# A change to a kernel

A Trainium2 kernel in Tile for eight cores. Each change is traced through the code before it is run; then its result is given, and at the end why.

## The inputs

From the reference program:

~~~python
D_MODEL = 1024
BATCH = 1
SEQ = 256
DEPTH = 2
GRID_W = 64
CTX_LEN = 256
M_HEADS = 4
M_DQK = 128
M_DV = 256
M_CHUNK = 64
M_QK = M_HEADS * M_DQK
M_V = M_HEADS * M_DV
M_GATES = 2 * 2 * M_HEADS
A_HEADS = 8
A_KV_HEADS = 2
A_GROUP = A_HEADS // A_KV_HEADS
A_HD = 128
A_Q = A_HEADS * A_HD
A_KV = A_KV_HEADS * A_HD
Q_BLOCK = 128
ROPE_THETA = 10000.0
C_WIDTH = D_MODEL
CONV_K = 3
D_FF = 4 * D_MODEL
N_MOD = 6
EPS = 1e-6
COL_SIZES = (M_QK, M_QK, M_V, M_V, M_GATES, A_Q, A_KV, A_KV, C_WIDTH, C_WIDTH, C_WIDTH, D_MODEL, D_MODEL, D_MODEL)
IN_COLS = sum(COL_SIZES)
kernel_name = 'hybrid_mlstm_gqa_shortconv_prefix_block'
_drawn_inputs = setup_float32
def setup_float32(seed: int = 0) -> dict:
    key = jax.random.key(0)
    ks = jax.random.split(key, 24)
    nrm = jax.random.normal
    f32 = jnp.float32
    ib = 0.1 * nrm(ks[8], (DEPTH, 2, 1, M_HEADS), f32)
    fb = 3.0 + jnp.linspace(0.0, 3.0, M_HEADS, dtype=f32)[None, None, None, :] + 0.1 * nrm(ks[9], (DEPTH, 2, 1, M_HEADS), f32)
    return {
        'x': nrm(ks[0], (BATCH, SEQ, D_MODEL), f32),
        'c': nrm(ks[1], (BATCH, D_MODEL), f32),
        'ctx': nrm(ks[2], (BATCH, CTX_LEN, D_MODEL), f32),
        'c_ctx': nrm(ks[3], (D_MODEL,), f32),
        'w_ada': nrm(ks[4], (DEPTH, D_MODEL, N_MOD * D_MODEL), f32) * (0.5 * D_MODEL ** -0.5),
        'b_ada': 0.02 * nrm(ks[5], (DEPTH, N_MOD * D_MODEL), f32),
        'norm1': 1.0 + 0.05 * nrm(ks[6], (DEPTH, D_MODEL), f32),
        'norm2': 1.0 + 0.05 * nrm(ks[7], (DEPTH, D_MODEL), f32),
        'w_in': nrm(ks[10], (DEPTH, D_MODEL, IN_COLS), f32) * D_MODEL ** -0.5,
        'mlstm_gate_b': jnp.concatenate([ib, fb], axis=2),
        'mlstm_norm': 1.0 + 0.05 * nrm(ks[11], (DEPTH, M_V), f32),
        'q_norm': 1.0 + 0.05 * nrm(ks[12], (DEPTH, A_HD), f32),
        'k_norm': 1.0 + 0.05 * nrm(ks[13], (DEPTH, A_HD), f32),
        'conv_w': nrm(ks[14], (DEPTH, CONV_K, C_WIDTH), f32) * CONV_K ** -0.5,
        'w_proj_m': nrm(ks[15], (DEPTH, M_V, D_MODEL), f32) * M_V ** -0.5,
        'w_proj_a': nrm(ks[16], (DEPTH, A_Q, D_MODEL), f32) * A_Q ** -0.5,
        'w_proj_c': nrm(ks[17], (DEPTH, C_WIDTH, D_MODEL), f32) * C_WIDTH ** -0.5,
        'w_out': nrm(ks[18], (DEPTH, D_MODEL, D_MODEL), f32) * D_MODEL ** -0.5,
        'w_up': nrm(ks[19], (DEPTH, D_MODEL, D_FF), f32) * D_MODEL ** -0.5,
        'w_down': nrm(ks[20], (DEPTH, D_FF, D_MODEL), f32) * D_FF ** -0.5,
        'final_norm': 1.0 + 0.05 * nrm(ks[21], (D_MODEL,), f32),
    }
def setup_float32(seed=0):
    import zlib
    import numpy as np
    out = dict(_drawn_inputs(seed))
    spreads = {}
    factors = {'mlstm_norm': 8.0, 'q_norm': 8.0, 'k_norm': 8.0}
    for name, (base, spread) in spreads.items():
        noise = np.random.default_rng([zlib.crc32(name.encode()), seed]).standard_normal(out[name].shape)
        drawn = base * np.exp(spread * noise) if base else spread * noise
        out[name] = __import__('jax').numpy.asarray(drawn.astype(out[name].dtype))
    for name, factor in factors.items():
        out[name] = (out[name] * factor).astype(out[name].dtype)
    return out
def setup_inputs():
    return {k: jnp.asarray(v).astype(jnp.bfloat16) for k, v in setup_float32(0).items()}
~~~

## The kernel

This version passes the check below. Parts that the changes do not touch are left out, as marked.

~~~python
import numpy as np
import concourse.bass as bass
from concourse import mybir
BF = mybir.dt.bfloat16
F32 = mybir.dt.float32
I32 = mybir.dt.int32
AF = mybir.ActivationFunctionType
OP = mybir.AluOpType
AX = mybir.AxisListType
EPS = 1e-6
COL = dict(mq=0, mk=512, mv=1024, mo=2048, mg=3072, aq=3088, ak=4112, av=4368,
           u=4624, gb=5648, gc=6672, ga=7696, gB=8720, gC=9744)
GROUPS = [list(range(8))]
# ... lines 14 to 39 left out
class K:
# ... lines 41 to 62 left out
    def sb(self, shape, dt, name, tag=None, bufs=None):
        kw = {}
        if bufs:
            kw["bufs"] = bufs
        return self.pool.tile(shape, dt, name=name, tag=tag or name, **kw)
# ... lines 68 to 72 left out
    def rsqrt(self, src, shape, scale, name):
        v = self.nc.vector
        x = self.sb(shape, F32, name + "x", tag="nwx", bufs=2)
        y = self.sb(shape, F32, name + "y", tag="nwy", bufs=2)
        t = self.sb(shape, F32, name + "t", tag="nwt", bufs=2)
        v.tensor_scalar(x[:], src, scale, EPS, op0=OP.mult, op1=OP.add)
        v.tensor_scalar(t[:].bitcast(I32), x[:].bitcast(I32), 1, None, op0=OP.logical_shift_right)
        v.tensor_scalar(y[:].bitcast(I32), t[:].bitcast(I32), -1.0, MAGIC, op0=OP.mult, op1=OP.add)
        for _ in range(2):
            v.scalar_tensor_tensor(t[:], y[:], -0.5, y[:], op0=OP.mult, op1=OP.mult)
            v.tensor_tensor(t[:], t[:], x[:], op=OP.mult)
            v.scalar_tensor_tensor(y[:], t[:], 1.5, y[:], op0=OP.add, op1=OP.mult)
        return y
# ... lines 86 to 99 left out
        with tc.tile_pool(name="sb", bufs=1) as self.pool, \
# ... lines 101 to 111 left out
    def load_win(self, l, names, gate=None):
        nc, ins, wp, pid = self.nc, self.ins, self.wp, self.pid
        w = ins["w_in"]
        W = self.W
        def src(c0, off, n):
            return w[l, :, bass.ds(off + c0, n)].rearrange("(k p) c -> p k c", p=128)
        for nm in names:
            n = dict(mg=16, mv=256, mo=256, at=384).get(nm, 128)
            W[nm] = wp.tile([128, 8, n], BF, name=f"w{nm}{l}", tag="w" + nm)
            if nm == "mg":
                self.ld(W[nm][:], w[l, :, 3072:3088].rearrange("(k p) c -> p k c", p=128), gate)
            elif nm == "at":
                kv = (pid // 4) * 128
                for j, (sn, off) in enumerate((("aq", pid * 128), ("ak", kv), ("av", kv))):
                    self.ld(W["at"][:, :, j * 128:(j + 1) * 128], src(COL[sn], off, 128), gate)
            elif nm[0] == "m":
                self.ld(W[nm][:], src(COL[nm], self.head * n, n), gate)
            else:
                self.ld(W[nm][:], src(COL[nm], pid * 128, 128), gate)
    def load_post(self, l, names, gate=None):
        nc, ins, wp, pid = self.nc, self.ins, self.wp, self.pid
        W = self.W
        for nm in names:
            if nm[0] == "p":
                W[nm] = wp.tile([128, 8, 128], BF, name=f"w{nm}{l}", tag="w" + nm)
                src = ins["w_proj_" + nm[1]][l, :, bass.ds(pid * 128, 128)].rearrange("(k p) c -> p k c", p=128)
            elif nm == "out":
                W[nm] = wp.tile([128, 1024], BF, name=f"wout{l}", tag="wout")
                src = ins["w_out"][l, bass.ds(pid * 128, 128), :]
            elif nm == "up":
                W[nm] = wp.tile([128, 8, 512], BF, name=f"wup{l}", tag="wup")
                src = ins["w_up"][l, :, bass.ds(pid * 512, 512)].rearrange("(k p) c -> p k c", p=128)
            else:
                W[nm] = wp.tile([128, 4, 1024], BF, name=f"wdown{l}", tag="wdown")
                src = ins["w_down"][l, bass.ds(pid * 512, 512), :].rearrange("(j p) c -> p j c", p=128)
            self.ld(W[nm][:], src, gate)
    def load_ada(self, l, c0, n, parts, gate=None):
        o = 0
        for t in parts:
            m = t.shape[2]
            self.ld(t, self.ins["w_ada"][l, :, bass.ds(self.pid * n + (c0 + o), m)].rearrange("(k p) c -> p k c", p=128), gate)
            o += m
    def mods(self, parts, bias, dst):
        n = sum(t.shape[2] for t in parts) // 128
        pm = self.psum()
        i = 0
        for t in parts:
            for u in range(t.shape[2] // 128):
                for k in range(8):
                    self.mm(pm[:, i * 2:i * 2 + 2], t[:, k, u * 128:(u + 1) * 128], self.sc[:, k, :], k == 0, k == 7, pm)
                i += 1
        m = self.sb([128, n, 2], F32, f"mods{n}")
        self.last = self.nc.vector.tensor_tensor(m[:], pm[:, 0:2 * n].rearrange("p (a b) -> p a b", b=2), bias.unsqueeze(2).to_broadcast([128, n, 2]), op=OP.add)
        self.bcast(dst, m[:], "R p a b -> S p R a b")
        return m
    def body(self):
        tc, nc, ins, pid = self.tc, self.nc, self.ins, self.pid
        sb, psum = self.sb, self.psum
        from concourse.masks import make_identity
        q, g = nc.sync, nc.gpsimd
        self.W = {}
        ENG = mybir.EngineType
        crow = sb([16, 128], BF, "crow")
        rows = sb([128, 128], BF, "rows")
        xin = [sb([128, 2, 1024], BF, f"xin{s}", tag=("P", "rSI")[s]) for s in range(2)]
        adaA = self.wp.tile([128, 8, 256], BF, name="adaA", tag="wmo")
        gbt = sb([128, 2], BF, "gbt")
# ... lines 179 to 185 stand in the diff
        self.modB1 = sb([128, 8, 6, 2], F32, "modB1")
        self.G = {}
        rope_np, mask_np = _tables()
        rope_d = nc.inline_tensor(rope_np, name="rope_tab")
        mask_d = nc.inline_tensor(mask_np, name="mask_tab")
        self.rope = sb([128, 2, 2, 128], F32, "rope")
        maskf = sb([128, 512], F32, "maskf", tag="og")
# ... lines 193 to 195 left out
        self.ordered = True
        with tc.manual_schedule(engines={ENG.PE, ENG.Activation, ENG.DVE, ENG.SP, ENG.Pool}):
            q.dma_start(out=crow[0:8, :], in_=ins["c"][0, :].rearrange("(k p) -> k p", p=128))
            q.dma_start(out=crow[8:16, :], in_=ins["c_ctx"][:].rearrange("(k p) -> k p", p=128))
            q.dma_start(out=xin[0][:], in_=ins["x"][0].rearrange("(j p) f -> p j f", p=128))
            q.dma_start(out=xin[1][:], in_=ins["ctx"][0].rearrange("(j p) f -> p j f", p=128))
            self.load_ada(0, 0, 256, [adaA[:]])
# ... lines 203 to 210 left out
            with tc.collective(replica_groups=GROUPS, shared_outs=[self.modA[:]], sems=1) as cc:
                self.cc, self.sem_i = cc, 0
# ... lines 213 to 218 left out
                for j, nm in enumerate(("q_norm", "k_norm")):
                    g.dma_start(out=qkg_b[:, :, j, :], in_=ins[nm][:, :].partition_broadcast(128))
# ... lines 221 to 223 left out
                nc.scalar.activation(sct[:], pt[:, 0:16], AF.Tanh, scale=0.5)
# ... lines 225 to 228 left out
                nc.vector.scalar_tensor_tensor(sc[:].rearrange("p k s -> p s k"), sct[:].rearrange("p (s k) -> p s k", s=2), 1.0,
                                               cc_[:].rearrange("p (s k) -> p s k", s=2), op0=OP.add, op1=OP.mult)
# ... lines 231 to 234 left out
                hs = sb([128, 4], F32, "hs4")
# ... lines 236 to 280 left out
        for d in range(2):
            g.tensor_copy(self.sel[:, d:d + 1], identf[:, 32 * d:32 * d + 1])
            g.tensor_tensor(self.selb[:, d:d + 1], identf[:, 32 * d:32 * d + 1], identf[:, 64 + 32 * d:65 + 32 * d], op=OP.add)
            g.tensor_scalar(self.nsel[:, d, :], self.selb[:, d:d + 1].to_broadcast([128, 128]), -1.0, None, op0=OP.mult)
# ... lines 285 to 288 left out
        self.ordered = False
        sc1 = self.modcol(0, 1)
        G = sb([128, 8, 2], F32, "G00")
        nc.vector.scalar_tensor_tensor(G[:], sc1, 1.0, colA[:, 8:16].unsqueeze(2).to_broadcast([128, 8, 2]), op0=OP.add, op1=OP.mult)
        sh = self.modcol(0, 0)
        B0 = {}
        for s in range(2):
            B0["xn1_%d" % s] = sb([128, 8, 256], BF, f"xn1_{s}_0", tag=f"X{s}")
        for k in range(8):
            nc.scalar.activation(B0["xn1_1"][:, k, :], px[k][:, 256:512], AF.Identity, bias=sh[:, k, 1:2], scale=G[:, k, 1:2])
            nc.vector.tensor_scalar(B0["xn1_0"][:, k, :], px[k][:, 0:256], G[:, k, 0:1], sh[:, k, 0:1], op0=OP.mult, op1=OP.add)
        self.gb = sb([128, 2], F32, "gb")
        self.ngb = sb([128, 2], F32, "ngb")
        g.tensor_copy(self.gb[:], gbt[:])
# ... lines 303 to 305 left out
        def late_setup():
            pt2 = psum(BF)
            self.tr(pt2[:, 0:128], rows[:], ident[:], pt2)
            self.cols = cols = sb([128, 128], F32, "cols")
            nc.vector.tensor_copy(cols[:, 18:28], pt2[:, 16:26])
            nc.vector.tensor_copy(cols[:, 36:44], pt2[:, 26:34])
            nc.vector.tensor_copy(cols[:, 44:74], pt2[:, 34:64])
            pxt = psum(BF)
            for k in range(8):
                self.tr(pxt[:, k * 64:(k + 1) * 64], xrow[:, k * 128:(k + 1) * 128], ident[0:64, 0:64], pxt)
            self.xres = [sb([128, 8, 32], F32, f"xres{s}") for s in range(2)]
            for s in range(2):
                nc.vector.tensor_copy(self.xres[s][:], pxt[:, 0:512].rearrange("p (k s t) -> p k s t", k=8, s=2)[:, :, s, :])
        self.late_setup = late_setup
        for nm in ("yc", "ya", "ym"):
            B0[nm] = sb([128, 8, 512], BF, f"{nm}0", tag=nm)
        adaB = self.wp.tile([128, 8, 512], BF, name="adaB", tag="wup")
# ... lines 323 to 377 stand in the diff
                xb = sb([128, 8, 16], BF, "fxb", bufs=2)
                nc.vector.tensor_tensor(xb[:], xn[:], self.cols[:, 60:68].unsqueeze(2).to_broadcast([128, 8, 16]), op=OP.mult)
                self.bcast_ap(fin[s][:].rearrange("p k (r t) -> p k r t", r=8), fin[s], xb[:], "R p k t -> S p k R t")
                pf = psum(BF)
                for k in range(8):
                    self.tr(pf[:, k * 128:(k + 1) * 128], fin[s][:, k, :], self.ident[:], pf)
                fs = sb([128, 1024], BF, "fs", bufs=2)
                nc.scalar.copy(fs[:, 0:512], pf[:, 0:512])
# ... lines 386 to 408 stand in the diff
    def bcast_ap(self, dst_ap, dst, src, pat, kind="repeat"):
        cc = self.cc
        s = cc.sems[self.sem_i]
        self.sem_i += 1
        inc = cc.remote_dma_broadcast_einops(dst_ap, src, remote_sem=s, **{kind: pat})
        cc.wait_inc(s, inc, acquire=[dst_ap])
    def modcol(self, l, j):
        if l == 0 and j < 2:
            t, o = self.modA, j * 8
        elif l == 0:
            t, o = self.modB0, (j - 2) * 8
        else:
            t, o = self.modB1, j * 8
        return t[:].rearrange("p r u s -> p (r u) s")[:, o:o + 8, :]
    def make_G(self, l, which):
        j = 0 if which == 0 else 3
        g0 = (28 if which == 0 else 44) + l * 8
        G = self.sb([128, 8, 2], F32, f"G{l}{which}")
        self.nc.vector.scalar_tensor_tensor(G[:], self.modcol(l, j + 1), 1.0, self.cols[:, g0:g0 + 8].unsqueeze(2).to_broadcast([128, 8, 2]),
                                            op0=OP.add, op1=OP.mult)
        self.G[l, which] = G
    def stat(self, x, t):
        nc = self.nc
        sq = self.sb([128, 8, 32], BF, "sq", bufs=2)
        nc.scalar.activation(sq[:, :, 0:t], x[:], AF.Square)
# ... lines 434 to 436 left out
        return self.rsqrt_act(ps[:, 0:t], [128, t], 1.0 / 1024, "st")
    def norm_ag(self, s, x, l, which, t, dst, ms=None):
        nc, sb = self.nc, self.sb
        ms = s if ms is None else ms
        bc = lambda ap: ap[:, :, ms:ms + 1].to_broadcast([128, 8, t])
        xg = sb([128, 8, 32], F32, "nxg", bufs=2)
        nc.gpsimd.tensor_tensor(xg[:, :, 0:t], x[:], bc(self.G[l, which][:]), op=OP.mult)
        r = self.stat(x, t)
        nc.vector.tensor_tensor(xg[:, :, 0:t], xg[:, :, 0:t], r[:].unsqueeze(1).to_broadcast([128, 8, t]), op=OP.mult)
        xb = sb([128, 8, t], BF, "nxb", tag=f"nxb{t}", bufs=2)
        self.last_xn = nc.vector.tensor_tensor(xb[:], xg[:, :, 0:t], bc(self.modcol(l, 0 if which == 0 else 3)), op=OP.add)
        self.bcast_ap(dst[:].rearrange("p k (r t) -> p k r t", r=8), dst, xb[:], "R p k t -> S p k R t")
    def gains(self, l):
        sb, g = self.sb, self.nc.gpsimd
# ... lines 451 to 461 left out
    def mixers(self, l, B, hooks):
        nc, tc, sb, psum, W, mm = self.nc, self.tc, self.sb, self.psum, self.W, self.mm
        full = l == 0
        ns = 2 if full else 1
        n = ns * 256
        xl, xc = B["xn1_0"], B["xn1_1"]
        seg = (xc, xl)
        v, a_, g = nc.vector, nc.scalar, nc.gpsimd
        v2 = lambda ap: ap.rearrange("p (s t) -> p s t", s=2)
        st = {}
        xo = sb([128, 8, 2, 128], BF, f"xo{l}", tag="xo")
        SI = sb([128, 2, 512], F32, f"rSI{l}", tag="rSI")
        SP, IT = SI[:, 0, :], SI[:, 1, :]
# ... lines 475 to 483 left out
        if not full:
            g.memset(ssq[:], 1.0)
        def own():
            self.last_xo = v.tensor_copy(xo[:, :, 0, :], xl[:, :, bass.ds(self.half * 128, 128)])
            if not full:
                hooks["own"]()
            if full:
                v.tensor_copy(xo[:, :, 1, :], xc[:, :, bass.ds(self.half * 128, 128)])
        def gates(i):
            if "wg" not in st:
                st["wg"] = 1
                wv = W["mg"][:].rearrange("p k (d t h) -> p k t d h", d=2, t=2)
                v.tensor_copy(wgx[:].rearrange("p k (t d m) -> p k t d m", t=2, d=2)[:, :, :, :, 0:1], wv[:, :, :, :, bass.ds(self.head, 1)])
            pg = psum()
            for k in range(8):
                mm(pg[:, 0:256], wgx[:, k, :], seg[i][:, k, :], k == 0, k == 7, pg)
            o = i * 256
            a_.activation(SP[0:1, o:o + 256], pg[64:65, 0:256], AF.Softplus, bias=self.ngb[64:65, l:l + 1], scale=-1.0)
            a_.activation(SP[32:33, o:o + 256], pg[96:97, 0:256][:, ::-1], AF.Softplus, bias=self.ngb[96:97, l:l + 1], scale=-1.0)
            v.tensor_scalar(IT[0:1, o:o + 256], pg[0:1, 0:256], self.gb[0:1, l:l + 1], None, op0=OP.add)
# ... lines 504 to 510 stand in the diff
            TA = self.TA
            a_.copy(TA[0:1, :], A[0:1, :])
            a_.copy(v2(TA[32:33, :]), v2(A[32:33, :])[:, :, ::-1])
            g.tensor_tensor(TA[64:65, :], A[0:1, :], TA[0:1, :], op=OP.subtract)
            g.tensor_tensor(v2(TA[96:97, :]), v2(A[32:33, :])[:, :, ::-1], v2(TA[32:33, :]), op=OP.subtract)
            v.tensor_tensor_scan(Q[:, 0, :], A[:], A[:], 0.0, op0=OP.max, op1=OP.max)
            v.tensor_tensor(Q[:, 1, :], NB[:], Q[:, 0, :], op=OP.subtract)
# ... lines 518 to 522 left out
            st.update(OWN=OWN)
# ... lines 524 to 527 left out
        def mk(i):
            pk = psum()
            for k in range(8):
                mm(pk[:, 0:256], W["mk"][:, k, :], seg[i][:, k, :], k == 0, k == 7, pk)
            a_.copy(kT[:, i * 256:(i + 1) * 256], pk[:, 0:256])
        def mq():
            pq = psum()
            for k in range(8):
                mm(pq[:, 0:128 * ns], W["mq"][:, k, :], xo[:, k, 0:ns, :], k == 0, k == 7, pq)
            a_.activation(qT[:, 0:ns, :], pq[:, 0:128 * ns].rearrange("p (s t) -> p s t", t=128), AF.Copy, scale=128.0 ** -0.5)
        def mv(i):
            pv = psum()
            for j in range(2):
                for k in range(8):
                    mm(pv[:, j * 256:(j + 1) * 256], seg[i][:, k, j * 128:(j + 1) * 128], W["mv"][:, k, :], k == 0, k == 7, pv)
            (a_.copy if i else v.tensor_copy)(VA[:, 2 * i:2 * i + 2, 0:256], pv[:].rearrange("p (j c) -> p j c", j=2))
# ... lines 544 to 546 left out
        def at(s):
            junk = sb([128, 128], F32, "junk")
            pa = []
            c0 = 0 if (full or s == 0) else 128
# ... lines 551 to 563 left out
            for j2 in range(2):
                for j in range(c0 // 128, 2):
                    src, r = pa[j2][:, j * 128:(j + 1) * 128], ra[:, 2 * j2 + j:2 * j2 + j + 1]
# ... lines 567 to 570 left out
            if s == 0:
                XA = sb([128, 2, 2, 128], F32, "XA")
                XB = sb([128, 2, 2, 128], F32, "XB")
                f = lambda ap: ap.rearrange("p a b (x h f) -> p (a b x) h f", x=2, h=2)
                g.tensor_tensor(f(XB[:])[:, :, 0, :], f(XN[:])[:, :, 1, :], f(self.GS[:])[:, :, 0, :], op=OP.mult)
                v.tensor_tensor(f(XB[:])[:, :, 1, :], f(XN[:])[:, :, 0, :], f(self.GS[:])[:, :, 1, :], op=OP.mult)
                v.tensor_tensor(XA[:], XN[:], self.GC[:], op=OP.mult)
                v.tensor_tensor(QK[:, 0:2], XA[:], XB[:], op=OP.add)
        def at_t():
            pt = psum(BF)
            for i in range(4):
                for j in range(2):
                    if j == 0 and not full and i >= 2:
                        continue
                    self.tr(pt[:, (j * 4 + i) * 128:(j * 4 + i + 1) * 128], QK[:, i, j, :], self.ident[:], pt)
            nq = 4 if full else 2
            v.tensor_copy(qkT[:, 0, 0:nq, :], pt[:, 0:128 * nq].rearrange("p (i t) -> p i t", t=128))
            a_.copy(qkT[:, 1], pt[:, 512:1024].rearrange("p (i t) -> p i t", t=128))
        def conv_mm():
            pgc, pu, pgb = psum(), psum(), psum()
            for nm, p in (("gc", pgc), ("u", pu), ("gb", pgb)):
                for i in range(ns):
                    for k in range(8):
                        mm(p[:, i * 256:(i + 1) * 256], W[nm][:, k, :], (xl, xc)[i][:, k, :], k == 0, k == 7, p)
            sv2 = lambda p: p[:, 0:n].rearrange("p (s t) -> p s t", t=256)
            gcs = sb([128, 2, 256], F32, "gcs")
            a_.copy(gcs[:, 0:ns, :], sv2(pgc))
            cu = self.keep([128, 2, 258], F32, "cu")
            if l == 0:
                g.memset(cu[:], 0.0)
            v.tensor_tensor(cu[:, 0:ns, 1:257], sv2(pu), gcs[:, 0:ns, :], op=OP.mult)
            cw = lambda kk: self.cols[:, 68 + 3 * l + kk:69 + 3 * l + kk]
            ct = sb([128, 2, 256], F32, "ctmp")
            a_.activation(ct[:, 0:ns, :], cu[:, 0:ns, 1:257], AF.Copy, scale=cw(1))
            v.scalar_tensor_tensor(ct[:, 0:ns, :], cu[:, 0:ns, 0:256], cw(0), ct[:, 0:ns, :], op0=OP.mult, op1=OP.add)
# ... lines 606 to 612 stand in the diff
            mx = sb([128, 4], F32, "mx")
            den = sb([128, 4], F32, "den")
            kTf = qkT[:, 1].rearrange("p i t -> p (i t)")
            for i in range(4 if full else 2):
                s0, nk = (0, 512) if i < 2 else (256, 256)
                if i == 3:
                    off = 256
# ... lines 620 to 624 left out
                v.tensor_reduce(mx[:, i:i + 1], pv_, axis=AX.X, op=OP.max)
                v.tensor_scalar(mx[:, i:i + 1], mx[:, i:i + 1], -sc, None, op0=OP.mult)
                a_.activation(P[:, i, 0:nk], pv_, AF.Exp, bias=mx[:, i:i + 1], scale=sc, accum_out=den[:, i:i + 1])
            v.reciprocal(den[:, 0:2 * ns], den[:, 0:2 * ns])
            for i in range(4 if full else 2):
                nk = 512 if i < 2 else 256
                v.tensor_scalar(P[:, i, 0:nk], P[:, i, 0:nk], den[:, i:i + 1], None, op0=OP.mult)
        PT = sb([128, 4, 256], BF, "PT")
        PTc = sb([128, 2, 256], BF, "PTc")
        def p_t():
            p = psum(BF)
            for i in range(2):
                for kt in range(4):
                    self.tr(p[:, kt * 256 + i * 128:kt * 256 + (i + 1) * 128], P[:, i, kt * 128:(kt + 1) * 128], self.ident[:], p)
            v.tensor_copy(PT[:].rearrange("p k q -> p (k q)"), p[:])
            if full:
                p = psum(BF)
                for i in range(2):
                    for kt in range(2):
                        self.tr(p[:, kt * 256 + i * 128:kt * 256 + (i + 1) * 128], P[:, 2 + i, kt * 128:(kt + 1) * 128], self.ident[:], p)
                a_.copy(PTc[:].rearrange("p k q -> p (k q)"), p[:, 0:512])
        def pv_mm():
# ... lines 647 to 649 left out
            if full:
                for kt in range(2):
                    mm(py[:, 256:512], vA[:, 2 + kt, :], PTc[:, kt, :], kt == 0, kt == 1, py)
            ya = sb([128, 512], BF, "ya_s")
            a_.copy(ya[:, 0:n], py[:, 0:n])
            self.bcast(B["ya"], ya[:, 0:n], "R p f -> S p R f")
        og = sb([128, 2, 256], F32, "og")
        def mo():
            po = psum()
            for i in range(ns):
                for k in range(8):
                    mm(po[:, i * 256:(i + 1) * 256], xo[:, k, i, :], W["mo"][:, k, :], k == 0, k == 7, po)
            a_.activation(og[:, 0:ns, :], po[:, 0:n].rearrange("p (s t) -> p s t", t=256), AF.Tanh, scale=0.5)
            g.tensor_scalar(og[:, 0:ns, :], og[:, 0:ns, :], 0.5, 0.5, op0=OP.mult, op1=OP.add)
            g.tensor_tensor(og[:, 0:ns, :], og[:, 0:ns, :], self.mgain[:, l:l + 1, :].to_broadcast([128, ns, 256]), op=OP.mult)
        flo = sb([128, 2, 2], F32, "flo")
        def columns():
            pc = psum()
# ... lines 668 to 672 left out
        def s_mm():
# ... lines 674 to 681 left out
            else:
                for i in range(4):
                    mm(pS[:, i * 128:(i + 1) * 128], kT[:, i * 128:(i + 1) * 128], qT[:, 0, :], True, True, pS)
                st["S"] = ((pS, 512),)
        E = [sb([128, 768], BF, f"E{d}") for d in range(2)]
        def weights(d):
# ... lines 688 to 690 left out
            def blk(p, c0, w, i):
                mm(p[:, c0:c0 + w], TA[:, i * 128:(i + 1) * 128], self.selb[:, d:d + 1].to_broadcast([128, w]), False, False, p)
            if full:
# ... lines 694 to 700 left out
                mm(pR2[:, 0:256], on, TM[:, 1:2, :].to_broadcast([128, 2, 128]), True, False, pR2)
# ... lines 702 to 704 left out
                R = (pR, pR2)
            else:
                mm(pR[:], on, TM[:, 1:2, :].to_broadcast([128, 4, 128]), True, False, pR)
# ... lines 708 to 710 left out
                R = (pR,)
            c = 0
            for (S, w), p in zip(st["S"], R):
                a_.activation(E[d][:, c:c + w], p[:, 0:w], AF.Exp)
                v.tensor_tensor(E[d][:, c:c + w], S[:, 0:w], E[d][:, c:c + w], op=OP.mult)
                c += w
        dn = sb([128, 2, 2], F32, "dn")
        HM = sb([128, 2, 256], F32, "HM")
        hs = sb([128, 2], F32, "hs")
        YM = sb([128, 2, 256], BF, "YM")
        num = {}
        def num_mm(d, s):
            p = psum()
            if s == 0:
                bl = ((128, 0), (256, 1), (512, 2), (640, 3)) if full else ((0, 0), (128, 1), (256, 2), (384, 3))
            else:
                bl = ((0, 0), (384, 1))
# ... lines 728 to 746 stand in the diff
                for dv in range(2):
                    c0 = (dv * ns + s) * 128
                    self.tr(pt[:, c0:c0 + 128], YM[:, s, dv * 128:(dv + 1) * 128], self.ident[:], pt)
            yms = sb([128, 512], BF, "ym_s")
            self.last_ym = a_.copy(yms[:, 0:n], pt[:, 0:n])
            self.bcast(B["ym"], yms[:, 0:n], "R p f -> S p R f")
        self.th = sb([128, 3, 512], F32, "th")
        def branch(b):
            nm = ("gC", "gB", "ga")[b]
            p = psum()
            for i in range(ns):
                for k in range(8):
                    mm(p[:, i * 256:(i + 1) * 256], W[nm][:, k, :], (xl, xc)[i][:, k, :], k == 0, k == 7, p)
            a_.activation(self.th[:, b, 0:n], p[:, 0:n], AF.Tanh, scale=0.5)
        hook = lambda nm: hooks.get(nm, lambda: None)()
        if full:
            gates(0), gates(1)
            own()
            chain()
            self.gains(0)
            mk(0), mk(1), mq()
            mv(0), mv(1)
            at(0)
# ... lines 770 to 784 stand in the diff
            hook("ym")
# ... lines 786 to 797 stand in the diff
            columns(), s_mm(), weights(0), weights(1)
            at_t()
# ... lines 800 to 813 stand in the diff
        T = 256 if full else 128
        t = T // 8
        def cols(ap, s):
            if full:
                return ap[:, s * 256:(s + 1) * 256]
            return ap.rearrange("p (r q t) -> p r q t", r=8, q=2)[:, :, s, :]
        def ymk(s, h, dv):
            if full:
                y = B["ym"][:].rearrange("p r (v s t) -> p r v s t", v=2, s=2)
                return y[:, 2 * h:2 * h + 2, dv, s, :]
            y = B["ym"][:].rearrange("p r (v a q t) -> p r v a q t", v=2, a=4, q=2)
            return y[:, 2 * h:2 * h + 2, dv, :, s, :]
        newx = {}
        xin = {}
        xres = self.xres
        ms = (lambda s: s) if full else (lambda s: 0)
        def stage1(s):
            acc = []
            for b, nm in enumerate(("yc", "ya", "ym")):
                p = psum()
                for k in range(8):
                    rhs = ymk(s, k // 2, k % 2) if nm == "ym" else cols(B[nm][:, k, :], s)
                    o = p[:, 0:T] if full or nm == "ym" else p[:, 0:T]
                    mm(o, W["p" + nm[1]][:, k, :], rhs, k == 0, k == 7, p)
                m = sb([128, 256], F32, f"mg{b}", bufs=2)
                th = cols(self.th[:, b, :] if full else self.th[:, b, 0:256], s)
                mv = m[:, 0:T] if full else m[:, 0:T].rearrange("p (r t) -> p r t", r=8)
                pv = p[:, 0:T] if full else p[:, 0:T].rearrange("p (r t) -> p r t", r=8)
                v.scalar_tensor_tensor(mv, th, 1.0, pv, op0=OP.add, op1=OP.mult)
                acc.append(m)
            g.tensor_tensor(acc[0][:, 0:T], acc[0][:, 0:T], acc[1][:, 0:T], op=OP.add)
            mb = sb([128, 256], BF, "mb", bufs=2)
            v.tensor_tensor(mb[:, 0:T], acc[0][:, 0:T], acc[2][:, 0:T], op=OP.add)
            self.partial(s, lambda ct: [(W["out"][:, ct * 128:(ct + 1) * 128], mb[:, 0:T])], B["ra%d" % s], T)
        def resid(s, r, x, j, half, nm):
            p = psum()
# ... lines 850 to 856 stand in the diff
            return xn
        def stage2(s):
# ... lines 859 to 866 stand in the diff
                    j = jj * 2 + j2
                    for k in range(8):
                        mm(p[:, j2 * T:(j2 + 1) * T], W["up"][:, k, j * 128:(j + 1) * 128], B["xn2_%d" % s][:, k, :], k == 0, k == 7, p)
                rl = sb([128, 512], F32, f"rl{jj}", tag=("XN", "QK")[jj])
# ... lines 871 to 889 stand in the diff
        for c2 in range(4):
            p = psum()
            for c in range(2):
                ct = c2 * 2 + c
                ops = f(ct)
                for i, (w, x) in enumerate(ops):
                    mm(p[:, c * T:(c + 1) * T], w, x, i == 0, i == len(ops) - 1, p)
            e = nc.scalar.copy if c2 % 2 else nc.vector.tensor_copy
            self.last_snd = e(snd[:, c2 * 2:c2 * 2 + 2, 0:T], p[:, 0:2 * T].rearrange("p (c t) -> p c t", c=2))
        src = snd[:, :, 0:T].rearrange("p c (r t) -> p c r t", r=8)
        self.bcast(dst, src, "R p c S t -> S p R c t", "rearrange")
~~~

## The check

Each version is built for the chip and then run in the instruction-level simulator with its race detector on. The run must end, and the outputs must be finite and agree with the reference within bounds. A version can fail by a data race, a semaphore race, a deadlock, NaN or inf, wrong values, a read of memory that it has not written, or a refusal by the build. The simulator fills memory that was never written with NaN and refuses most reads of bytes that still belong to an earlier tile. Tile gives a tile its slot at its first write; tiles of one tag take their slots in the order in which the code first writes them, while other ready work may be reordered; a deadlock over slots is found when the kernel is built. The race detector takes semaphore waits and drains, with what follows from them, as order. Queue order serves between TensorE's matmuls and transposes, except in the row-tile case below; on another engine it does not order a compute instruction's write after an earlier compute instruction's read, whatever the distance. It also counts as data races, when nothing orders them, two engines on one PSUM bank and 32-partition quadrant, reads included; two matmuls from different row tiles of one tiling mode into one bank and quadrant; and two Pool instructions in which different Q7 cores both read or both write the same 16 partitions, the cores being counted from each operand's start partition. A wait on an engine's compute instruction covers its earlier compute instructions. Most reads of SBUF or PSUM bytes last written under another tensor's name are refused, padding included.

## Change 1, to the kernel above

~~~diff
--- before.py
+++ after.py
@@ -179,7 +179,7 @@
         self.ident = ident = sb([128, 128], BF, "ident")
         identf = sb([128, 128], F32, "identf")
         self.ones = sb([128, 128], BF, "ones")
-        self.onef = sb([128, 512], F32, "onef")
+        self.onef = sb([128, 1], F32, "onef")
         self.eps = sb([128, 1], F32, "eps")
         self.modA = sb([128, 8, 2, 2], F32, "modA")
         self.modB0 = sb([128, 8, 4, 2], F32, "modB0")
@@ -323,55 +323,79 @@
         self.load_ada(0, 2048, 512, [adaB[:]])
         with tc.collective(replica_groups=GROUPS, shared_outs=[B0[nm][:] for nm in ("yc", "ya", "ym")] + [self.modB0[:], self.modB1[:]], sems=5) as cc:
             self.cc, self.sem_i = cc, 0
-            def modb0():
-                self.mods([adaB[:]], self.cols[:, 18:22], self.modB0)
-                self.make_G(0, 1)
-                W0 = self.W
-                ada1 = [self.wp.tile([128, 8, c], BF, name=f"ada1{t}", tag=t) for t, c in (("wmv", 256), ("wat", 384), ("wmk", 128))]
-                parts = [t[:] for t in ada1]
-                self.load_ada(1, 0, 768, parts)
-                swap(lambda: self.load_win(1, ("u", "gc", "gb")))
-                self.load_post(0, ("up",))
-                self.mods(parts, self.cols[:, 22:28], self.modB1)
-                self.make_G(1, 0)
-                self.make_G(1, 1)
-                swap(lambda: self.load_win(1, ("mg",)))
-            self.load_post(0, ("pc", "pa", "out", "pm", "down"))
             W1 = {}
             def swap(f):
                 W0, self.W = self.W, W1
                 f()
                 self.W = W0
-            self.mixers(0, B0, {"late": late_setup, "mod": modb0,
-                                "ym": lambda: swap(lambda: self.load_win(1, ("mq", "mo"), self.last_ym))})
+            def modb0():
+                self.mods([adaB[:]], self.cols[:, 18:22], self.modB0)
+                self.make_G(0, 1)
+                self.load_post(0, ("up",))
+                self.mods(parts, self.cols[:, 22:28], self.modB1)
+                self.make_G(1, 0)
+                self.make_G(1, 1)
+            def late():
+                late_setup()
+                ada1 = [self.wp.tile([128, 8, c], BF, name=f"ada1{t}", tag=t) for t, c in (("wmv", 256), ("wat", 384), ("wmk", 128))]
+                parts.extend(t[:] for t in ada1)
+                self.load_ada(1, 0, 768, parts)
+                swap(lambda: self.load_win(1, ("u", "gc", "gb", "mg")))
+            parts = []
+            self.load_post(0, ("pc", "pa", "out", "pm", "down"))
+            for _ in self.mixers(0, B0, {"late": late, "mod": modb0,
+                                "ym": lambda: swap(lambda: self.load_win(1, ("mq", "mo"), self.last_ym))}):
+                pass
         B0.update(C0 := self.ybufs(0))
-        def hook0(i, s):
-            if i == 0:
-                swap(lambda: self.load_win(1, (("at",), ("mk", "mv"))[s], self.last_snd))
-            if i == 1:
-                swap(lambda: self.load_win(1, (("gC",), ("gB", "ga"))[s], self.last_xn))
-        with tc.collective(replica_groups=GROUPS, shared_outs=[t[:] for t in C0.values()], sems=6) as cc:
+        B1 = {"xn1_%d" % s: sb([128, 8, 256], BF, f"xn1_{s}_1") for s in range(2)}
+        PE = mybir.EngineType.PE
+        with tc.collective(replica_groups=GROUPS, shared_outs=[t[:] for t in C0.values()] + [t[:] for t in B1.values()], sems=8) as cc:
             self.cc, self.sem_i = cc, 0
             self.gains(1)
             self.act_table(AF.Sqrt, self.th[:, 2, 0:1])
-            self.post(0, B0, hook0)
-        self.W = W1
-        B1 = self.xbufs(1)
-        with tc.collective(replica_groups=GROUPS, shared_outs=[t[:] for t in B1.values()], sems=5) as cc:
+            s1, s2, up, down, fin = self.post(0, B0)
+            xn = [None, None]
+            with tc.manual_schedule(engines={PE}):
+                self.ordered = True
+                s1(0), s1(1)
+                s2(0)
+                s2(1)
+                swap(lambda: self.load_win(1, ("at", "mk", "mv"), self.last_xn))
+                up(0), down(0)
+                swap(lambda: self.load_win(1, ("gC", "gB", "ga"), self.last_snd))
+                up(1)
+                xn[0] = fin(0)
+                self.norm_ag(0, xn[0], 1, 0, 32, B1["xn1_0"])
+                down(1)
+                self.ordered = False
+            def ctx():
+                xn[1] = fin(1)
+                self.norm_ag(1, xn[1], 1, 0, 32, B1["xn1_1"])
+            self.W = W1
+            self.xres = xn
+            l1 = self.mixers(1, B1, {"ctx": ctx, "own": lambda: self.load_post(1, ("pc", "pa", "pm", "out", "up", "down"), self.last_xo)})
+            next(l1)
+        for nm in ("yc", "ya", "ym"):
+            B1[nm] = sb([128, 8, 256], BF, f"{nm}1", tag=nm)
+        with tc.collective(replica_groups=GROUPS, shared_outs=[B1[nm][:] for nm in ("yc", "ya", "ym")], sems=3) as cc:
             self.cc, self.sem_i = cc, 0
-            for s in range(2):
-                self.norm_ag(s, self.xres[s], 1, 0, 32, B1["xn1_%d" % s])
-            self.mixers(1, B1, {"own": lambda: self.load_post(1, ("pc", "pa", "pm", "out", "up", "down"), self.last_xo)})
+            next(l1, None)
         B1.update(C1 := self.ybufs(1))
         with tc.collective(replica_groups=GROUPS, shared_outs=[t[:] for t in C1.values()], sems=6) as cc:
             self.cc, self.sem_i = cc, 0
             self.act_table(AF.Sqrt, self.th[:, 2, 0:1])
-            self.post(1, B1)
+            s1, s2, up, down, fin = self.post(1, B1)
+            xf = [None, None]
+            for f in (s1, s2, up, down):
+                for s in range(2):
+                    f(s)
+            for s in range(2):
+                xf[s] = fin(s)
         fin = [sb([128, 8, 128], BF, f"fin{s}", tag=("yc", "ya")[s]) for s in range(2)]
         with tc.collective(replica_groups=GROUPS, shared_outs=[f[:] for f in fin], sems=2) as cc:
             self.cc, self.sem_i = cc, 0
             for s in range(2):
-                x = self.xres1[s]
+                x = xf[s]
                 r = self.stat(x, 16)
                 xn = sb([128, 8, 16], F32, "fxn", bufs=2)
                 nc.vector.tensor_tensor(xn[:], x[:], r[:].unsqueeze(1).to_broadcast([128, 8, 16]), op=OP.mult)
@@ -386,23 +410,14 @@
                 nc.vector.tensor_copy(fs[:, 512:1024], pf[:, 512:1024])
                 ov = self.outs[0][0, :, :].rearrange("(r q t) f -> q r t f", r=8, q=2, t=16)
                 nc.sync.dma_start(out=ov[s], in_=fs[:])
-    def xbufs(self, l):
-        sb = self.sb
-        n = 512 if l == 0 else 256
-        B = {}
-        for s in range(2):
-            B["xn1_%d" % s] = sb([128, 8, 256], BF, f"xn1_{s}_{l}", tag=f"X{s}")
-        for nm in ("yc", "ya", "ym"):
-            B[nm] = sb([128, 8, n], BF, f"{nm}{l}", tag=nm)
-        return B
     def ybufs(self, l):
         sb = self.sb
         T = 256 if l == 0 else 128
         B = {}
         for s in range(2):
             B["ra%d" % s] = sb([128, 8, 8, T // 8], BF, f"ra{s}_{l}", tag=f"X{s}")
-            B["xn2_%d" % s] = sb([128, 8, T], BF, f"xn2_{s}_{l}", tag=("P", "rQ")[s])
-            B["rb%d" % s] = sb([128, 8, 8, T // 8], BF, f"rb{s}_{l}", tag=("xo", "rSI")[s])
+            B["xn2_%d" % s] = sb([128, 8, T], BF, f"xn2_{s}_{l}", tag=("P", "rSI")[s])
+            B["rb%d" % s] = sb([128, 8, 8, T // 8], BF, f"rb{s}_{l}", tag=("xo", "rQ")[s])
         return B
     def bcast(self, dst, src, pat, kind="repeat"):
         return self.bcast_ap(dst[:], dst, src, pat, kind)
@@ -504,7 +519,7 @@
             v.tensor_scalar(IT[32:33, o:o + 256], pg[32:33, 0:256][:, ::-1], self.gb[32:33, l:l + 1], None, op0=OP.add)
         def chain():
             NB = sb([128, 512], F32, "rNB")
-            v.tensor_tensor_scan(NB[:], self.onef[:], SP[:], 0.0, op0=OP.mult, op1=OP.add)
+            v.tensor_tensor_scan(NB[:], self.onef[:].to_broadcast([128, 512]), SP[:], 0.0, op0=OP.mult, op1=OP.add)
             A = sb([128, 512], F32, "rA")
             v.tensor_tensor(A[:], IT[:], NB[:], op=OP.add)
             Q = sb([128, 2, 512], F32, f"rQ{l}", tag="rQ")
@@ -606,7 +621,9 @@
             v.scalar_tensor_tensor(ct[:, 0:ns, :], cu[:, 0:ns, 2:258], cw(2), ct[:, 0:ns, :], op0=OP.mult, op1=OP.add)
             yc = sb([128, 512], BF, "yc_s")
             v.tensor_tensor(yc[:, 0:n].rearrange("p (s t) -> p s t", t=256), ct[:, 0:ns, :], sv2(pgb), op=OP.mult)
-            self.bcast(B["yc"], yc[:, 0:n], "R p f -> S p R f")
+            st["yc"] = yc
+        def conv_out():
+            self.bcast(B["yc"], st["yc"][:, 0:n], "R p f -> S p R f")
         sc = 128.0 ** -0.5
         P = sb([128, 4, 512], BF, f"P{l}", tag="P")
         def scores():
@@ -728,19 +745,22 @@
             for b, (c0, i) in enumerate(bl):
                 mm(p[:, 0:257], E[d][:, c0:c0 + 128], VA[:, i, :], b == 0, b == len(bl) - 1, p)
             num[d, s] = p
-        def combine(s):
-            for d in range(2):
-                v.tensor_scalar(dn[:, s, d:d + 1], num[d, s][:, 256:257], 0.0, None, op0=OP.add)
-            dd = dn[:, s, :]
+        def combine():
+            for s in range(ns):
+                for d in range(2):
+                    v.tensor_copy(dn[:, s, d:d + 1], num[d, s][:, 256:257])
+            dd = dn[:, 0:ns, :]
             v.scalar_tensor_tensor(dd, dd, -1.0, dd, op0=OP.mult, op1=OP.max)
-            v.tensor_tensor(dd, dd, flo[:, :, s], op=OP.max)
+            v.tensor_tensor(dd, dd, flo[:, :, 0:ns].rearrange("p d s -> p s d"), op=OP.max)
             v.reciprocal(dd, dd)
-            a_.activation(HM[:, s, :], num[0, s][:, 0:256], AF.Copy, scale=dn[:, s, 0:1])
-            v.scalar_tensor_tensor(HM[:, s, :], num[1, s][:, 0:256], dn[:, s, 1:2], HM[:, s, :], op0=OP.mult, op1=OP.add)
-            hj = sb([128, 256], F32, "hj")
-            a_.activation(hj[:], HM[:, s, :], AF.Square, accum_out=hs[:, s:s + 1])
-            rh = self.rsqrt(hs[:, s:s + 1], [128, 1], 1.0 / 256, "rh")
-            v.scalar_tensor_tensor(YM[:, s, :], HM[:, s, :], rh[:], og[:, s, :], op0=OP.mult, op1=OP.mult)
+            for s in range(ns):
+                a_.activation(HM[:, s, :], num[0, s][:, 0:256], AF.Copy, scale=dn[:, s, 0:1])
+                v.scalar_tensor_tensor(HM[:, s, :], num[1, s][:, 0:256], dn[:, s, 1:2], HM[:, s, :], op0=OP.mult, op1=OP.add)
+                hj = sb([128, 256], F32, "hj")
+                a_.activation(hj[:], HM[:, s, :], AF.Square, accum_out=hs[:, s:s + 1])
+            rh = self.rsqrt(hs[:, 0:ns], [128, ns], 1.0 / 256, "rh")
+            for s in range(ns):
+                v.scalar_tensor_tensor(YM[:, s, :], HM[:, s, :], rh[:, s:s + 1], og[:, s, :], op0=OP.mult, op1=OP.mult)
         def ym_out():
             pt = psum(BF)
             for s in range(ns):
@@ -770,15 +790,13 @@
             columns(), s_mm(), weights(0), weights(1)
             at(1)
             hook("late")
-            conv_mm()
+            conv_mm(), conv_out()
             at_t()
             num_mm(0, 0), num_mm(1, 0)
-            mo()
-            combine(0)
             scores()
             num_mm(0, 1), num_mm(1, 1)
-            hook("mod")
-            combine(1)
+            mo()
+            combine()
             p_t()
             pv_mm()
             ym_out()
@@ -786,12 +804,20 @@
             branch(0)
             branch(1)
             branch(2)
+            hook("mod")
         else:
-            own()
-            conv_mm()
+            with tc.manual_schedule(engines={mybir.EngineType.PE}):
+                self.ordered = True
+                own()
+                conv_mm()
+                gates(0)
+                hooks["ctx"]()
+                self.ordered = False
+            yield
+            conv_out()
             at(0)
+            mk(0), mq()
             gates(1), mk(1), mv(1)
-            gates(0), mk(0), mq()
             chain()
             mv(0)
             at(1)
@@ -800,14 +826,14 @@
             mo()
             scores()
             num_mm(0, 0), num_mm(1, 0)
-            combine(0)
+            combine()
             p_t()
             pv_mm()
             ym_out()
             branch(0)
             branch(1)
             branch(2)
-    def post(self, l, B, hook=None):
+    def post(self, l, B):
         nc, sb, psum, W, mm = self.nc, self.sb, self.psum, self.W, self.mm
         v, a_, g = nc.vector, nc.scalar, nc.gpsimd
         full = l == 0
@@ -850,7 +876,7 @@
             for k in range(8):
                 mm(p[:, 0:T], self.ident[:], r[:, k].rearrange("p c t -> p (c t)"), k == 0, k == 7, p)
             gt = self.modcol(l, j)[:, :, ms(s):ms(s) + 1].to_broadcast([128, 8, t])
-            xn = sb([128, 8, t], F32, f"{nm}{s}_{l}")
+            xn = sb([128, 8, t], F32, f"{nm}{s}_{l}", tag=f"{nm}{s}" if nm == "xm" else f"xres{s}")
             pv = p[:, 0:T].rearrange("p (c t) -> p c t", c=8)
             v.scalar_tensor_tensor(xn[:], pv, half, gt, op0=OP.mult, op1=OP.mult)
             v.tensor_tensor(xn[:], xn[:], x, op=OP.add)
@@ -859,8 +885,9 @@
             x = xres[s][:] if full else xres[0][:].rearrange("p c (q t) -> p c q t", q=2)[:, :, s, :]
             newx[s] = resid(s, B["ra%d" % s], x, 2, 0.5, "xm")
             self.norm_ag(s, newx[s], l, 1, t, B["xn2_%d" % s], ms(s))
-        def stage3(s):
-            h = sb([128, 4, 256], BF, f"hh{s}", tag=("XA", "XB")[s])
+        hh = {}
+        def up(s):
+            h = hh[s] = sb([128, 4, 256], BF, f"hh{s}", tag=("XA", "XB")[s])
             for jj in range(2):
                 p = psum()
                 for j2 in range(2):
@@ -871,19 +898,11 @@
                 a_.activation(rl[:, 0:2 * T], p[:, 0:2 * T], AF.Relu)
                 v.tensor_tensor(h[:, jj * 2:jj * 2 + 2, 0:T], p[:, 0:2 * T].rearrange("p (j t) -> p j t", j=2),
                                 rl[:, 0:2 * T].rearrange("p (j t) -> p j t", j=2), op=OP.mult)
-            self.partial(s, lambda ct: [(W["down"][:, j, ct * 128:(ct + 1) * 128], h[:, j, 0:T]) for j in range(4)], B["rb%d" % s], T)
-        def stage4(s):
-            nx = resid(s, B["rb%d" % s], newx[s][:], 5, 1.0, "xf")
-            xin[s] = nx
-        for i, st in enumerate((stage1, stage2, stage3, stage4)):
-            for s in range(2):
-                st(s)
-                if hook:
-                    hook(i, s)
-        if full:
-            self.xres = [xin[0], xin[1]]
-        else:
-            self.xres1 = [xin[0], xin[1]]
+        def down(s):
+            self.partial(s, lambda ct: [(W["down"][:, j, ct * 128:(ct + 1) * 128], hh[s][:, j, 0:T]) for j in range(4)], B["rb%d" % s], T)
+        def fin(s):
+            return resid(s, B["rb%d" % s], newx[s][:], 5, 1.0, "xf")
+        return stage1, stage2, up, down, fin
     def partial(self, s, f, dst, T):
         nc, sb, psum, mm = self.nc, self.sb, self.psum, self.mm
         snd = sb([128, 8, 256], BF, "snd", bufs=2)
~~~

### Trace

1. Hunks in order.
 - `onef` shrinks from [128,512] to [128,1] F32.
 - `modb0` is split. `late` now holds the ada1 loads (tags wmv, wat, wmk) and the layer-1 `u, gc, gb, mg` loads; "mod" keeps the mods arithmetic and the `up` load.
 - The layer-0 post collective goes from 6 to 8 semaphores and gains B1 `xn1_0`/`xn1_1` under tags of their own. Post is called piece by piece under a PE manual schedule.
 - `mixers` becomes a generator. Its layer-1 first part (`own`, `conv_mm`, `gates(0)`, `ctx`) runs in the post collective; the rest runs in a 3-semaphore collective.
 - `ybufs` swaps tags: `xn2_1` moves to rSI, `rb1` to rQ.
 - `chain` broadcasts `onef`.
 - `conv_out` is split off `conv_mm`.
 - `combine` covers all s at once.
 - `resid` uses tags xm{s} and xres{s}.
 - `stage3` becomes `up` and `down`; `stage4` becomes `fin`.

2. `onef[:].to_broadcast([128, 512])` as the first input of `tensor_tensor_scan`: is the operand legal? It is an SBUF read with a zero step along the free dimension, and partitions still come from dim 0 at one row per step. `SP` also starts at partition 0, so both inputs share a quadrant. The fill of `onef` is in left-out lines; nothing printed indexes past column 0. Nothing is found here.

3. Layer-0 setup: is `parts` filled before `self.mods(parts, ...)`? `hook("late")` runs after `at(1)`, and `hook("mod")` after `branch(2)`. `parts = []` is bound before the generator is driven, and `late` extends that same list. Its widths are 256+384+128 = 768, which makes 6 column blocks, matching `cols[:, 22:28]`. `swap` and `W1` are defined before use. The for loop runs the generator, and in the full branch no `yield` is met, so the whole layer is traced. `self.cols` is made in `late_setup`, before the conv and before "mod".

4. Is there a slot cycle over wup? adaB holds wup until the first `mods` reads it, and `load_post(0, ("up",))` follows that. ada1 takes wmv, wat and wmk after `mv(1)`, `mk(1)` and `at(1)`, the readers of the old weights. The layer-1 `at, mk, mv` loads come after `mods` has read ada1. No cycle shows in the code's order.

5. Semaphore counts. Layer-0 mixers: yc, ya, ym, modB0, modB1 = 5, against sems=5. Post 0: two `ra`, two `xn2`, two `rb` and two `xn1` broadcasts = 8, against sems=8; the last is index 7, in `ctx`. The next collective: `conv_out`, `pv_mm`, `ym_out` = 3, against sems=3. Post 1 stays at 6. The counts agree.

6. Tag swap: who holds rSI and rQ in layer 1? `rSI1` is first written by `gates(0)`, in the first part of `mixers(1)`. Its previous holder `xn2_1` is last read in `up(1)`, which is traced earlier. `rQ1` is first written in `chain`, after the yield, and its previous holder `rb1` is read in `fin(1)` within `ctx`. xo1 follows `rb0`, read in `fin(0)`, which precedes `own`. These orders hold.

7. `xres` tags: `xf0_0` takes xres0 after `stage2(0)` has read the old residual, because `fin` comes later. In layer 1, `xf0_1` takes it after both `stage2` calls have read `xres[0]`. `self.xres = xn` is a list; `post(1)` uses index 0, set by `fin(0)`. This closes. Space: `xn1` adds 8 KiB, `onef` gives back about 2 KiB, and the merged xm/xf tags give back about 4 KiB. The growth is small and the full total cannot be formed.

8. `combine`: `dn[:, 0:ns, :]` is (s,d), and `flo` rearranged "p d s -> p s d" matches it. `hs[:, 0:ns]` is written for each s before `rsqrt`, and `rh[:, s:s + 1]` is one value per partition. Layer 0 keeps four numerator PSUM tiles live; `mo` and the score tiles also need banks, with the 8-bank order set by first writes. The four are released by `combine`, which needs `og` from `mo` and one more bank at a time. The left-out score lines hide the remaining count, so no fault is claimed there.

9. The new head of layer 1, traced call by call. `xl, xc = B["xn1_0"], B["xn1_1"]`. `own` copies `xl`, and with `full` false skips `xc`. `conv_mm` has ns=1 and reads `(xl, xc)[0]`, again `xl`. Both follow `self.norm_ag(0, xn[0], 1, 0, 32, B1["xn1_0"])`, so their bytes exist.

10. Next is `gates(0)`. Which stream does index 0 name? `seg = (xc, xl)`, so `mm(pg[:, 0:256], wgx[:, k, :], seg[i][:, k, :], ...)` with i=0 reads `xc`, which is `B1["xn1_1"]`. This order is the reverse of `conv_mm`'s tuple. At k=0 it reads `xn1_1[:,0,:]`, at k=3 `[:,3,:]`, at k=7 `[:,7,:]`: all 256 columns of each.

11. Who has written `xn1_1` by then? The only printed writer is `self.norm_ag(1, xn[1], 1, 0, 32, B1["xn1_1"])` inside `ctx`, and `hooks["ctx"]()` is called after `gates(0)`. The tile is fresh: `sb([128, 8, 256], BF, f"xn1_{s}_1")` has a tag of its own, so no earlier bytes exist under that name. The replaced code ran both `norm_ag` calls before `mixers(1)`, and its early call was `gates(1)`, the `xl` half.

12. Could a reorder save it? The block is `manual_schedule(engines={PE})`, so PE keeps the code's order: the eight gate matmuls precede the matmuls of `fin(1)` and its statistic. Dependencies are traced in code order, so the later broadcast stands as a write after this read, and no wait on its semaphore precedes the read. The core's own send of `xn1_1` needs `fin(1)` on PE, which is behind `gates(0)`, so at least that core's rank slot, a 32-column share of every k, cannot have arrived. The read of unwritten bytes is certain on every schedule.

13. Could a race or a deadlock come first? A peer's send into `xn1_1` during the read would be an unordered remote write, but that peer's own send also stands behind its `gates(0)`, which makes the same read. `gates(0)` has nothing to wait for at all, so it does not hang for lack of data; `shared_outs` names the tile without filling it. NaN in the gates would be a consequence of the same read.

14. The post-yield calls `mk(0)`, `gates(1)` and `mv(0)` come after `ctx` and are fed. The certain fault ranked first is the matmul operand `seg[0]` in `gates(0)`, read before its only write. The forecast is a refusal of a read of memory that was never written, with NaN or a race as lesser alternatives.

Verdict before the run: it reads memory that it has not written, or goes out of bounds (chance of passing: 4 in 100).

### Result

The version read memory that it had not written, or went out of bounds.

~~~text
concourse.bass_interp.WorkerFailure: Worker process crashed during simulation: 1 (exit code 1), 2 (exit code 1), 3 (exit code 1), 5 (exit code 1), 6 (exit code 1), 7 (exit code 1), 8 (exit code 1)
Worker 1 raised RuntimeError: Attempt to read data for sbuf tensor xn1_1_1_1074 (id: 149) accessed memory that's uninitialized
(The other workers' errors are in this exception's `raised`, and on stderr.)
~~~

## Trying a fix

Steps 10 to 12 found this fault. The tensor `xn1_1_1_1074` in worker 1's error is `B1["xn1_1"]`, read as `seg[0]` by `gates(0)` before `ctx` fills it. The early call must be `gates(1)`, which reads `xn1_0`; `gates(0)` must take its place after the yield.

~~~diff
--- before.py
+++ after.py
@@ -811,5 +811,5 @@
                 own()
                 conv_mm()
-                gates(0)
+                gates(1)
                 hooks["ctx"]()
                 self.ordered = False
@@ -818,5 +818,5 @@
             at(0)
             mk(0), mq()
-            gates(1), mk(1), mv(1)
+            gates(0), mk(1), mv(1)
             chain()
             mv(0)
~~~

The early gates now read `xn1_0`, whose broadcast precedes them, and the context gates follow `ctx`. Both halves of `SP` and `IT` are still written before `chain`, and the semaphore counts and tile sizes stay as they were. The first write of `wgx` moves with neither call. What remains is a second fault behind the first, in the left-out lines or in the new PE order; passing is likely. Chance of passing: 80 in 100.

The patched version passed the check.

The run confirms that exchanging the two `gates` indices is enough; the patched version was not run on a chip. It cures the fault and gives up nothing: one gate half still runs before `ctx`. Two uses of "must" in the try are too strong: "The early call must be `gates(1)`" and "`gates(0)` must take its place after the yield". Calling `hooks["ctx"]()` before `gates(0)` would also put the writer first, at the price of the early gates before `ctx`.

## Why change 1 failed

The rule is that a read of an acquired buffer is ordered after the announcements for that buffer that precede it in the code, and not by itself after a later one. `cc.wait_inc` does not hold earlier accesses of the acquired buffer, so a read placed before it waits for no count of that broadcast. In the replaced code both `norm_ag` calls stood before `mixers(1)`, so either gate half was safe there. The code's order and the message bear it out here. A chip would be harmed too (not run): the matmul would take whatever bytes lie there, and nothing orders the broadcast before it.

The trace in hindsight. The forecast was right. Steps 9 to 12 decided it. Step 11's "its early call was `gates(1)`, the `xl` half" stands: in the replaced code that call came before `gates(0)`. Three side remarks are wrong or unsupported, and none bears on the verdict. Step 6 says that `rSI1` is first written by `gates(0)`, but `gates` writes only partitions 0 and 32 of it and the scan in `chain` reads all 128, so a left-out line must write the rest, and its place is not printed. Step 8 says that `combine` needs one more bank at a time, but `combine` takes no PSUM tile, and its last reads of the numerators fill `HM`, before `og` is read. Step 13's "nothing to wait for at all" goes too far: the gate matmuls still wait for `wgx`, which is copied from the loaded `W["mg"]`; they lack only a wait for `xn1_1`. Steps 2, 7 and 8 leaned on left-out lines for the fill of `onef`, total space and score banks; the patched version keeps those changes, so its pass settles them for the check. It likewise settles the semaphore counts of step 5 and the slot orders of steps 4 and 6.

To carry over. When a call is moved ahead of a later broadcast, resolve its index through the tuple it actually uses, here `seg = (xc, xl)` against `(xl, xc)`, and confirm that the tile's writer comes earlier in the code.
